# A change to a kernel

A Trainium2 kernel in raw Bass. Each change is traced through the code before it is run; then its result is given, and at the end why.

## The inputs

From the reference program:

~~~python
D_MODEL = 1024
BATCH = 1
SEQ = 512
DEPTH = 1
MIX_WIDTH = D_MODEL
POOL_WIDTH = D_MODEL // 4
POOL_WINDOWS = (2, 4, 8, 16)
POOL_GROUP = POOL_WIDTH // len(POOL_WINDOWS)
HEAD_DIM = 64
ATTN_WIDTH = MIX_WIDTH - POOL_WIDTH
N_HEADS = ATTN_WIDTH // HEAD_DIM
DILATED_CONFIGS = ((128, 1), (512, 4), (2048, 16))
BLOCK = 128
ROPE_THETA = 10000.0
IN_WIDTH = POOL_WIDTH + 3 * ATTN_WIDTH
_FF_RAW = -(-8 * D_MODEL // 3)
D_FF = ((_FF_RAW + 255) // 256) * 256
EPS = 1e-6
DEPTH_2 = 2
CHUNK = 64
N_MIXERS = 2
RET_HEADS = 4
RET_QK_DIM = 256
RET_V_DIM = 512
RET_IN = 2 * RET_HEADS * RET_QK_DIM + 2 * RET_HEADS * RET_V_DIM
SB_HEADS = 16
SB_HEAD_DIM = D_MODEL // SB_HEADS
SB_QBLOCK = 128
FFN_HIDDEN = -(-(8 * D_MODEL) // (3 * 256)) * 256
N_RET = (DEPTH_2 + 1) // 2
N_SB = DEPTH_2 // 2
_drawn_inputs = setup_inputs
def setup_inputs(seed=0):
    out = dict(first_inputs(seed))
    for name, value in second_inputs(seed + 1).items():
        if name != "x":
            out[name + "_2"] = value
    return out
def setup_inputs(seed=0):
    import zlib
    import numpy as np
    out = dict(_drawn_inputs(seed))
    spreads = {}
    factors = {'mix_norm_2': 3.348,
     'ffn_norm_2': 4.622,
     'ret_out_norm_2': 7.667,
     'sb_q_norm_2': 99.496,
     'sb_k_norm_2': 99.315}
    for name, (base, spread) in spreads.items():
        noise = np.random.default_rng([zlib.crc32(name.encode()), seed]).standard_normal(out[name].shape)
        drawn = base * np.exp(spread * noise) if base else spread * noise
        out[name] = __import__('jax').numpy.asarray(drawn.astype(out[name].dtype))
    for name, factor in factors.items():
        out[name] = (out[name] * factor).astype(out[name].dtype)
    return out
~~~

## The kernel

This version passes the check below. Parts that the changes do not touch are left out, as marked.

~~~python
from contextlib import ExitStack
import numpy as np
import concourse.bass as bass
from concourse import mybir
P = 128
T = 512
D = 1024
DC = D // P
FF = 2816
FC = FF // P
HALF = FC // 2
NS = 8
NC = FC - NS
PRO = 4
EARLY = NS + NC - 2
POOL_TILES = 2
PAIRS1 = 6
RET_H, RET_QT, RET_VT = 4, 2, 4
# ... lines 19 to 27 left out
U_ATTN = U_POOL + POOL_TILES
U_OUT1 = U_ATTN + 3 * PAIRS1
U_FFN1 = U_OUT1 + DC
U_DOWN1 = U_FFN1 + 2 * NC
U_RET = U_DOWN1 + 2 * DC
RET_UNITS = 2 * RET_QT + 2 * RET_VT
U_RETO = U_RET + RET_H * RET_UNITS
U_FFN2 = U_RETO + 2 * DC
U_DOWN2 = U_FFN2 + 2 * NC
U_SB = U_DOWN2 + 2 * DC
U_OUT3 = U_SB + 3 * PAIRS3
U_FFN3 = U_OUT3 + DC
U_DOWN3 = U_FFN3 + 2 * NC
U_END = U_DOWN3 + 2 * DC
STRETCHES = [(U_DOWN1, DC, False), (2 * DC, HALF, True), (U_DOWN2 - U_RET, DC, False), (2 * DC, HALF, True),
# ... lines 43 to 51 left out
T_AT = [0, 512, 1024, 896]
# ... lines 53 to 57 left out
class Unit:
    def __init__(self, first, i=0, step=0):
        assert step % 2 == 0
        self.s = first % 2
        self.m = i * (step // 2) + first // 2 if step else first // 2
        self.first = first
    def __add__(self, n):
        u = Unit(self.first + n)
        u.m = self.m + ((self.first + n) // 2 - self.first // 2)
        return u
    @property
    def index(self):
        return self.m * 2 + self.s
class Steps:
    def __init__(self, eng, sem):
        self.eng, self.sem, self.base, self.n, self.start = eng, sem, 0, 0, 0
    def at(self, index, per, but=0):
        self.n = 0
        self.base = index * per + (self.start - but)
    def end(self, count=None):
# ... lines 78 to 84 left out
def build(nc, ins, out_t):
    ctx = ExitStack()
    with ctx:
# ... lines 88 to 91 left out
        def sem(name):
            return ctx.enter_context(nc.semaphore(name))
# ... lines 94 to 97 left out
        HH = sb("HH", [P, DC, T], F32R)
        HL = sb("HL", [P, DC, T], F32R)
        RAW = [sb(f"RAW{s}", [P, HALF, P]) for s in range(2)]
        WH = [sb(f"WH{s}", [P, HALF, P], F32R) for s in range(2)]
        WL = [sb(f"WL{s}", [P, HALF, P], F32R) for s in range(2)]
        RB = sb("RB", [P, T])
        ACC = sb("ACC", [P, T])
        SQ = scratch([(f"SQ{s}", [P, T]) for s in range(2)])
# ... lines 106 to 116 left out
        SH7, SL7, TH, HD, _, S3, TL, R = scratch([
# ... lines 118 to 134 left out
        def place(u, chunks=DC):
            if isinstance(u.m, int) and u.index in OWN:
                return OWN[u.index]
            if isinstance(u.m, int) and u.index == 4:
                return RAW7[:], WH[0][:, 0:DC, :], WL[0][:, 0:DC, :]
            return tuple(t[u.s][:, 0:chunks, :] for t in (RAW, WH, WL))
# ... lines 141 to 156 left out
        _, QL, KL, SL, VL = scratch([
            ("UP_TO_QT2", [P, 35 * T]), ("QL", [P, RET_QT, T], F32R), ("KL", [P, RET_QT, T], F32R),
            ("SL", [P, WIDE], F32R), ("VL", [P, TB, T], F32R)])
        _, VH, _, QH, KH = scratch([
# ... lines 161 to 174 left out
        U_LAST = U_OUT3 + 2
        MASK, V3, SQ3 = ACC, SQ[0], SQ[1]
        GS, US, CW = ACC, SQ[0], SQ[1][:, 0:T // 2]
# ... lines 178 to 187 left out
        B = [ctx.enter_context(nc.psum_tensor(f"B{n}", [P, T], F32)) for n in range(8)]
        s_raw = [sem(f"raw_landed{s}") for s in range(2)]
        s_hi = sem("weights_hi")
        s_lo = sem("weights_lo")
        s_hi_used = sem("weights_hi_used")
        s_unit = sem("unit_done")
# ... lines 194 to 226 left out
        s_gate = sem("gate_scaled")
        s_silu = sem("silu_done")
        s_up = sem("up_scaled")
        s_hidden = sem("hidden_done")
        t_landed_1 = sem("seven_gate_blocks_landed")
        t_landed_2 = sem("seven_up_blocks_landed")
        t_b22 = sem("seven_input_block_scaled")
        t_difference = sem("seven_input_difference")
        t_input = sem("seven_input_sum")
        t_input_hi = sem("seven_input_sum_hi")
        t_input_lo = sem("seven_input_sum_lo")
        t_sum = sem("seven_weight_sum")
        t_hi = sem("seven_weight_hi")
        t_lo = sem("seven_weight_lo")
# ... lines 241 to 249 stand in the diff
        s_m = sem("mixed_ready")
        s_dve = sem("vector_steps")
        s_act = sem("scalar_steps")
        def gain(base, c):
            return GAINS[:, bass.ds(c + base, 1)]
        def wait_unit(eng, u):
            eng.wait_ge(s_unit, u.index + 1)
        def split_hi(act, u, chunks):
            if not chunks:
                return
            raw, wh, _ = place(u, chunks)
            act.wait_ge(s_raw[u.s], u.m * 16 + 16)
            if isinstance(u.m, int) and u.index in OWN:
                act.wait_ge(s_unit, OWN_FREE[u.index])
            elif not (isinstance(u.m, int) and u.index < 2):
                act.wait_ge(s_hi_used, u.index + 1 - back(u))
            if isinstance(u.m, int) and u.index == 4:
                act.wait_ge(s_lo, 3)
            act.copy(wh, raw).then_inc(s_hi, 1)
        def use_unit(pe, u, bank, chunks, xh, xl, k0=0, start=True, stop=True, before=None):
            if before is not None:
                start_unit(pe, u, bank, chunks, xh, xl, before, k0, start)
                finish_unit(pe, u, bank, chunks, xh, xl, before, k0, stop)
                return
            high_part(pe, u, bank, chunks, xh, xl, k0, start)
            low_part(pe, u, bank, chunks, xh, k0, stop)
        def high_part(pe, u, bank, chunks, xh, xl, k0=0, start=True, halfway=None, at=DC // 2):
            wh = WH[u.s]
            pe.wait_ge(s_hi, u.index + 1)
# ... lines 279 to 284 left out
        def low_part(pe, u, bank, chunks, xh, k0=0, stop=True):
            wl = WL[u.s]
            pe.wait_ge(s_lo, u.index + 1)
# ... lines 288 to 290 left out
            mm.then_inc(s_unit, 1)
        def start_unit(pe, u, bank, chunks, xh, xl, before, k0=0, start=True):
            wh, wl, lag = WH[u.s], WL[u.s], 2
            pe.wait_ge(s_hi, u.index + 1)
# ... lines 295 to 303 left out
        def some_chunks(pe, u, bank, which, xh, xl, before, weights=None):
            wh, wl = weights or (WH[u.s], WL[u.s])
# ... lines 306 to 313 left out
        def finish_unit(pe, u, bank, chunks, xh, xl, before, k0=0, stop=True, weights=None):
# ... lines 315 to 320 left out
        FIRST, SECOND = slice(0, T // 2), slice(T // 2, T)
        Q1, Q2, Q7, Q6, Q5, Q3, Q4 = (slice(4 * n, 4 * n + 4) for n in range(7))
        Q12 = slice(0, 8)
        T1, T2, T3, T4 = (slice(4 * n, 4 * n + 4) for n in range(4))
        LANDED_1 = SUMS7[:, Q12, :]
        A11, A12 = SUMS7[:, Q1, :], SUMS7[:, Q2, :]
        A21, A22 = R[:, 0:4, :], R[:, 4:8, :]
# ... lines 328 to 418 left out
        def _(sp):
# ... lines 420 to 427 left out
            for count, chunks, large in STRETCHES:
# ... lines 429 to 465 left out
                if first == U_SB:
                    with sp.Fori(start, (U_LAST - U_SB) // 2) as i:
# ... lines 468 to 470 left out
                    sp.wait_ge(s_raw[0], Unit(U_LAST - 2).m * 16 + 16)
                    sp.dma_start(RAW4[:], stream[at[large] + U_LAST - U_SB]).then_inc(s_raw[0], 16)
                    load_unit(Unit(U_LAST + 1), stream[at[large] + U_LAST + 1 - U_SB], chunks)
                    start = (U_LAST - U_SB) // 2 + 1
                if start < count // 2:
                    with sp.Fori(start, count // 2) as i:
                        for n in range(2):
                            load_unit(Unit(first + n, i, 2), stream[i * 2 + (at[large] + n)], chunks)
                first += count
                at[large] += count
# ... lines 481 to 484 left out
            sp.dma_start(out_t[:, DC - 1, SECOND], X[:, DC - 1, SECOND]).then_inc(s_out, 16)
            sp.wait_ge(s_out, 16 * DC + 16)
        @block.gpsimd
        def _(pool):
            def split_lo(u, chunks):
                raw, wh, wl = place(u, chunks)
                pool.wait_ge(s_hi, u.index + 1)
                if not (isinstance(u.m, int) and (u.index < 2 or u.index in OWN)):
                    pool.wait_ge(s_unit, u.index + 1 - back(u))
                pool.tensor_tensor(wl, raw, wh.bitcast(F32), ALU.subtract).then_inc(s_lo, 1)
            pool.memset(RB[:], 0.0).then_inc(s_warm, 1)
            pool.memset(UP[:], 0.0).then_inc(a_zero, 1)
# ... lines 497 to 506 stand in the diff
                    split_lo(Unit(1), chunks)
                    pool.wait_ge(s_sq_used, DC)
                    for n in range(2, 6):
                        split_lo(Unit(n), chunks)
                    start = 3
                if first in (U_OUT1 + 6, U_DOWN1 + 14, U_RET):
                    for n in range(count):
                        if first + n < U_RET + 4 and first == U_RET:
                            continue
                        if first + n == U_RET + 4:
                            pool.wait_ge(s_sq_used, 8 * 4 + 8)
                            pool.wait_ge(s_lo, Unit(U_RET + 4).index)
                        split_lo(Unit(first + n), chunks)
                    start = count // 2
                if first == U_SB + 2:
                    pool.wait_ge(b_sql, 1)
                    split_lo(Unit(U_SB + 2), chunks)
                    pool.wait_ge(b_qk, 2)
                    split_lo(Unit(U_SB + 3), chunks)
                    start = 1
                if first == U_LAST:
                    pool.wait_ge(s_hi, Unit(U_LAST).index + 1)
                    pool.wait_ge(b_z, 8 * PAIRS3)
                    pool.wait_ge(b_lo, 2 * PAIRS3)
                    pool.tensor_tensor(WL4[:], RAW4[:], WH4[:].bitcast(F32), ALU.subtract).then_inc(s_lo, 1)
                    split_lo(Unit(U_LAST + 1), chunks)
                    start = 1
                if start < count // 2:
                    with pool.Fori(start, count // 2) as i:
# ... lines 536 to 539 left out
        def _(pe):
# ... lines 541 to 551 left out
            def last_by_halves(n, t, units, chunks, xh, xl, banks, means):
                outs = [(B[b][:, 0:T // 2], half) for b, half in zip(banks, (FIRST, SECOND))]
                mean_first, mean_second = (B[b][:, 0:T // 2] for b in means)
                for u in units[:-1]:
                    _, wh, wl = place(u, chunks)
# ... lines 557 to 568 left out
                _, wh, wl = place(u, chunks)
# ... lines 570 to 601 left out
            def first_units_after_post(u0, which, n, mean):
                units = [(B[bank], *place(Unit(u0 + k))[1:]) for k, bank in enumerate((2, 3, 4))]
                pe.wait_ge(s_hi, Unit(u0 + 2).index + 1)
                pe.wait_ge(s_lo, Unit(u0 + 2).index + 1)
# ... lines 606 to 615 left out
                for c in range(BY_HALVES):
                    chunk(c, FIRST, lambda: pe.wait_ge(f_h_hi, c + 1), lambda: pe.wait_ge(f_h, c + 1), first=(c == 0))
                for c in range(DC - 2):
                    chunk(c, SECOND if c < BY_HALVES else slice(0, T), lambda: pe.wait_ge(s_h_hi, 8 * which + c + 1),
# ... lines 620 to 624 left out
                for bank, wh, _ in units:
                    pe.matmul(bank[:], wh[:, DC - 2, :], HL[:, DC - 2, :], start=False, stop=False)
                pe.wait_ge(s_h, 8 * which + DC)
                for bank, wh, _ in units:
                    pe.matmul(bank[:], wh[:, DC - 1, :], HH[:, DC - 1, :], start=False, stop=False)
                    pe.matmul(bank[:], wh[:, DC - 1, :], HL[:, DC - 1, :], start=False, stop=False).then_inc(s_hi_used, 1)
                for bank, _, wl in units:
                    pe.matmul(bank[:], wl[:, DC - 2, :], HH[:, DC - 2, :], start=False, stop=False)
                    pe.matmul(bank[:], wl[:, DC - 1, :], HH[:, DC - 1, :], start=False, stop=True).then_inc(s_unit, 1)
            def ffn(f, u0, before, n=None):
                def pair(i, before=None):
                    if before is None:
                        pe.wait_ge(s_gate, i + NC * f)
                    use_unit(pe, Unit(u0, i, 2), B[0][:], DC, HH, HL, before=before)
                    if before is not None and n is not None:
                        mean_of_sum(n)
                    if before is None:
                        pe.wait_ge(s_up, i + NC * f)
                    use_unit(pe, Unit(u0 + 1, i, 2), B[1][:], DC, HH, HL)
                if before is None:
                    pe.wait_ge(s_taken, 8)
                    use_unit(pe, Unit(u0 + 3), B[5][:], DC, HH, HL)
                    high_part(pe, Unit(u0 + 4), B[0][:], DC, HH, HL, halfway=lambda: mean_of_sum(n), at=5)
                    low_part(pe, Unit(u0 + 4), B[0][:], DC, HH)
                    use_unit(pe, Unit(u0 + 5), B[1][:], DC, HH, HL)
                    pe.wait_ge(s_gate, 1)
                    use_unit(pe, Unit(u0 + 6), B[2][:], DC, HH, HL)
                    pe.wait_ge(s_up, 1)
# ... lines 653 to 660 stand in the diff
                        pe.matmul(bank, wh, xh[:, rows.start + c, cols], start=(start and c == 0), stop=False,
                                  skip_group_check=True)
                        pe.matmul(bank, wh, xl[:, rows.start + c, cols], start=False, stop=False,
                                  skip_group_check=True)
                        mm = pe.matmul(bank, wl, xh[:, rows.start + c, cols], start=False, stop=(c == 3),
                                       skip_group_check=True)
                    mm.then_inc(t_product, 1)
                a, b, c_ = B[4][:, FIRST], B[5][:, FIRST], B[6][:, FIRST]
                upper, lower, every = slice(0, 4), slice(4, 8), slice(0, T // 2)
                lo0, bank0 = 6 * NS * f, (4 * NS + 4) * f
                def seven(i):
                    gate, up = Unit(u0 + 2 * PRO, i, 2), Unit(u0 + 2 * PRO + 1, i, 2)
                    pe.wait_ge(t_lo, i * 6 + (lo0 + 1))
                    pe.wait_ge(t_bank, i * 4 + (bank0 + 3))
                    product(Q1, HH, HL, upper, FIRST, a, start=True)
                    product(Q2, HH, HL, lower, FIRST, b, start=True)
                    pe.wait_ge(t_lo, i * 6 + (lo0 + 2))
                    pe.wait_ge(t_bank, i * 4 + (bank0 + 4))
# ... lines 679 to 700 stand in the diff
                    pair(i)
            def last_output(o, u0, chunks, xh, xl):
                whole, u = 4, Unit(u0 + 2 * DC - 1)
                pe.wait_ge(s_taken, 8 * o + DC - 2)
                use_unit(pe, Unit(u.index - 1), B[1][:], chunks, xh, xl, stop=False)
                high_part(pe, u, B[1][:], chunks, xh, xl, k0=chunks, start=False)
                wl = WL[u.s]
                pe.wait_ge(s_lo, u.index + 1)
                for c in range(whole):
                    pe.matmul(B[1][:], wl[:, c, :], xh[:, chunks + c, :], start=False, stop=False)
                for c in range(whole, chunks):
                    mm = pe.matmul(B[1][:, FIRST], wl[:, c, :], xh[:, chunks + c, FIRST], start=False, stop=(c == chunks - 1))
                mm.then_inc(e_first, 1)
                for c in range(whole, chunks):
                    mm = pe.matmul(B[6][:, SECOND], wl[:, c, :], xh[:, chunks + c, SECOND], start=(c == whole),
                                   stop=(c == chunks - 1))
                mm.then_inc(s_unit, 1)
            def outputs(o, u0, per, chunks, xh, xl, before, started=0, halves=None, last=False):
                def two(i, before=None, back=1, banks=2):
                    for b in range(banks):
                        if before is None:
                            pe.wait_ge(s_taken, i * 2 + (8 * o + b - back))
                        for q in range(per):
                            use_unit(pe, Unit(u0 + per * b + q, i, 2 * per), B[b][:], chunks, xh, xl,
# ... lines 725 to 864 left out
            def first_unit(u, bank):
                for c in range(DC + 2):
# ... lines 867 to 872 left out
                    if c < DC:
                        pe.wait_ge(s_h, c + 1)
                        pe.matmul(bank, WH[u.s][:, c, :], HH[:, c, :], start=(c == 0), stop=False)
                        hi = pe.matmul(bank, WH[u.s][:, c, :], HL[:, c, :], start=False, stop=False)
# ... lines 877 to 901 left out
            def ret_head(h, first):
# ... lines 903 to 906 left out
                def project_v(n):
                    u = unit(n)
                    pe.wait_ge(s_hi, u.index + 1)
                    if first:
                        for k in range(2):
# ... lines 912 to 919 left out
                            if n == 2 or k == 1:
                                pe.wait_ge(s_lo, u.index + 1)
                                for kl in (k,) if n == 2 else range(2):
                                    cl = 2 * n + kl
                                    wl = WL[u.s][:, RET_VT * kl:RET_VT * (kl + 1), :]
# ... lines 925 to 930 left out
                    for k in range(2):
                        c = 2 * n + k
                        wh, wl = (w[u.s][:, RET_VT * k:RET_VT * (k + 1), :] for w in (WH, WL))
# ... lines 934 to 941 left out
                def first_v():
                    def chunk(c, blocks, ready_hi, ready, done=False):
# ... lines 944 to 946 left out
                        wh, wl = (w[u.s][:, RET_VT * (c % 2):RET_VT * (c % 2 + 1), :] for w in (WH, WL))
# ... lines 948 to 969 left out
                def values(d, bank):
                    for sb_ in range(TB):
                        out = B[bank][:, P * sb_:T]
                        vh, vl = (v[:, sb_, P * d:P * d + P] for v in (VH, VL))
                        wh, wl = (w[:, T_AT[sb_]:T_AT[sb_] + t_width(sb_)] for w in (SH, SL))
# ... lines 975 to 1069 left out
            def stick_stage(j, jp, a, ap):
# ... lines 1071 to 1085 left out
                def later(h):
# ... lines 1087 to 1089 left out
                    def add(weights, bank, o, at, w, start=False, stop=False, parts=(SPH, SPL)):
# ... lines 1091 to 1205 left out
        def _(act):
# ... lines 1207 to 1221 left out
            def ffn(f, u0, chunks_after, ahead=()):
                g_ffn = (G_FFN1, G_FFN2, G_FFN3)[f]
                group0 = NS * f
                def silu(i):
                    act.wait_ge(s_gate, i + (NC * f + 1))
                    act.activation(SG[:], G1[:], ACT.Silu).then_inc(s_silu, 1)
                def pair(i, chunks, splits=None, between=None):
                    first, second = (Unit(u0 + 2, i, 2), Unit(u0 + 3, i, 2)) if splits is None else splits
                    if first is not None:
                        split_hi(act, first, chunks)
                    silu(i)
                    if between is not None:
                        between()
                    if second is not None:
                        split_hi(act, second, chunks)
# ... lines 1237 to 1240 left out
                def input_sums_hi():
                    for n, form in enumerate((T3, T2, T4)):
                        act.wait_ge(t_input, 12 * f + 4 * n + 4)
                        act.copy(TH[:, form, :], TSUM[:, form, :]).then_inc(t_input_hi, 1)
# ... lines 1245 to 1247 left out
                def load(group):
                    act.dma_start(LANDED_1, blocks[group * 2]).then_inc(t_landed_1, 16)
                    act.dma_start(R[:], blocks[group * 2 + 1]).then_inc(t_landed_2, 16)
                def weight_hi(form, src):
                    act.copy(SH7[:, form, :], src).then_inc(t_hi, 1)
                def singles_hi(i):
                    act.wait_ge(t_landed_1, i * 16 + 16 * (group0 + 1))
                    weight_hi(Q12, LANDED_1)
                def sum_7_hi(i):
                    act.wait_ge(t_sum, i * 4 + (4 * group0 + 1))
                    weight_hi(Q7, SUMS7[:, Q7, :])
                def sum_6_hi(i):
                    act.wait_ge(t_sum, i * 4 + (4 * group0 + 2))
                    weight_hi(Q6, SUMS7[:, Q6, :])
                def sum_5_hi(i):
                    act.wait_ge(t_sum, i * 4 + (4 * group0 + 4))
                    weight_hi(Q5, SUMS7[:, Q5, :])
                def sum_3_hi(i):
                    act.wait_ge(t_sum, i * 4 + (4 * group0 + 3))
                    weight_hi(Q3, S3[:])
                def single_4_hi(i):
                    act.wait_ge(t_landed_2, i * 16 + 16 * (group0 + 1))
                    weight_hi(Q4, A22)
                def products_done(i, n):
# ... lines 1272 to 1298 stand in the diff
                    if t < NS:
                        act.wait_ge(t_hidden, group0 + t + 1)
                    else:
                        act.wait_ge(s_hidden, NC * f + t - NS + 1)
                    act.copy(MH[:, t, :], HD[:, t, :]).then_inc(s_m_hi, 1)
                def some_hidden(tiles):
                    for t in tiles:
                        hidden_hi(t)
                act.preload_act_table(ACT.Silu)
# ... lines 1308 to 1328 stand in the diff
                        c = i * 2 + b
                        splits = range(per)
                        if begun and per == 2 and b == 0:
                            splits = (1,)
                        elif begun and per == 1:
                            splits = (1,)
                        elif ahead:
                            splits = (1,) if b == 0 else ()
                        for q in splits:
                            split_hi(act, Unit(u0 + per * b + q + 2, i, 2 * per),
# ... lines 1339 to 1346 left out
                if begun and per == 1:
                    two(1, chunks, ahead=True)
                with act.Fori((2 if per == 1 else 1) if begun else 0, DC // 2 - 1) as i:
                    two(i, chunks)
                two(DC // 2 - 1, chunks_after)
            def outputs_post(o, n, u0, per, chunks, gain_post, ahead, behind):
                def take_square(c, b, u):
                    act.wait_ge(s_unit, u.index + 1)
# ... lines 1355 to 1409 left out
            blocks = ins["w_seven"].rearrange("u p (c n) -> u p c n", c=DC)
# ... lines 1411 to 1531 left out
            def ret_head(h):
# ... lines 1533 to 1552 left out
                def silu(d):
                    act.wait_ge(r_g, h * RET_VT + d + 1)
                    act.activation(SG2[:, d, :], (TA if d % 2 == 0 else TC)[:], ACT.Silu).then_inc(r_sg, 1)
# ... lines 1556 to 1604 left out
            def stick_stage(j, jp, a, ap):
# ... lines 1606 to 1637 left out
                def weights(h):
                    hd = a * 2 + h
                    if j is None:
                        for n, (_, _, at, w) in enumerate(LATER_PIECES[h]):
                            act.wait_ge(b_arg, hd * 3 + n + 1)
                            ins_ = act.activation(LG[:, h, at:at + w], LG[:, h, at:at + w], ACT.Exp)
                        ins_.then_inc(b_w, 1)
                        return
                    act.wait_ge(b_arg, hd * 3 + 3)
                    act.activation(LG[:, h, :], LG[:, h, :], ACT.Exp).then_inc(b_w, 1)
# ... lines 1648 to 1732 left out
        def _(dve):
# ... lines 1734 to 1749 left out
            def ffn(f, u0, banks=()):
                g_ffn = (G_FFN1, G_FFN2, G_FFN3)[f]
                group0 = NS * f
                def gate_scaled(i, gate):
                    wait_unit(dve, Unit(u0, i, 2))
                    dve.tensor_tensor(G1[:], gate, RB[:], ALU.mult).then_inc(s_gate, 1)
                def up_and_hidden(i, up):
                    wait_unit(dve, Unit(u0 + 1, i, 2))
                    dve.tensor_tensor(U1[:], up, RB[:], ALU.mult).then_inc(s_up, 1)
                    dve.wait_ge(s_silu, i + (NC * f + 1))
                    dve.wait_ge(s_up, i + (NC * f + 1))
                    dve.tensor_tensor(HD[:, i + NS, :], SG[:], U1[:], ALU.mult).then_inc(s_hidden, 1)
                    dve.wait_ge(s_hidden, i + (NC * f + 1))
                def pair(i, gate, up):
                    gate_scaled(i, gate)
                    up_and_hidden(i, up)
                def input_sums():
                    d1, t2, t3, t4 = (TSUM[:, form, :] for form in (T1, T2, T3, T4))
                    b22 = TB22
                    dve.tensor_tensor(d1, X[:, 0:4, SECOND], X[:, 0:4, FIRST], ALU.subtract).then_inc(t_difference, 1)
                    for c in range(4):
                        dve.wait_ge(t_b22, 4 * f + c + 1)
                        dve.scalar_tensor_tensor(out=t3[:, c, :], in0=X[:, c, SECOND], scalar=gain(g_ffn, c),
                                                 in1=b22[:, c, :], op0=ALU.mult,
                                                 op1=ALU.subtract).then_inc(t_input, 1)
                    dve.wait_ge(t_difference, f + 1)
                    for c in range(4):
                        dve.scalar_tensor_tensor(out=t2[:, c, :], in0=d1[:, c, :], scalar=gain(g_ffn, c),
                                                 in1=b22[:, c, :], op0=ALU.mult,
                                                 op1=ALU.subtract).then_inc(t_input, 1)
                    for c in range(4):
                        dve.wait_ge(t_input, 12 * f + 4 + c + 1)
                        dve.scalar_tensor_tensor(out=t4[:, c, :], in0=X[:, 4 + c, FIRST], scalar=gain(g_ffn, 4 + c),
                                                 in1=t2[:, c, :], op0=ALU.mult, op1=ALU.add).then_inc(t_input, 1)
                def input_sums_lo():
                    for n, form in enumerate((T3, T2, T4)):
                        dve.wait_ge(t_input_hi, 4 * f + n + 1)
                        dve.tensor_tensor(TL[:, form, :], TSUM[:, form, :], TH[:, form, :].bitcast(F32),
                                          ALU.subtract).then_inc(t_input_lo, 1)
                    dve.wait_ge(t_input_hi, 4 * f + 4)
                    for c in range(4):
                        mm = dve.scalar_tensor_tensor(out=TL[:, c, :], in0=TSUM[:, c, :],
                                                      scalar=gain(g_ffn, c), in1=TH[:, c, :].bitcast(F32),
                                                      op0=ALU.mult, op1=ALU.subtract)
                    mm.then_inc(t_input_lo, 1)
                s7, s6, s5 = (SUMS7[:, form, :] for form in (Q7, Q6, Q5))
                def sum_7(i):
                    dve.wait_ge(t_landed_1, i * 16 + 16 * (group0 + 1))
                    dve.wait_ge(t_landed_2, i * 16 + 16 * (group0 + 1))
                    dve.tensor_tensor(s7, A11, A21, ALU.add).then_inc(t_sum, 1)
                def sum_6(i):
                    dve.wait_ge(t_sum, i * 4 + (4 * group0 + 1))
                    dve.tensor_tensor(s6, s7, A22, ALU.add).then_inc(t_sum, 1)
                def sum_3(i):
                    dve.wait_ge(t_sum, i * 4 + (4 * group0 + 2))
                    dve.tensor_tensor(S3[:], s6, A12, ALU.add).then_inc(t_sum, 1)
                def minus_sum_5():
                    dve.scalar_tensor_tensor(out=s5, in0=A21, scalar=-1.0, in1=A22, op0=ALU.mult,
                                             op1=ALU.subtract).then_inc(t_sum, 1)
                def lo(i, n, form, x):
                    dve.wait_ge(t_hi, i * 6 + (6 * group0 + n))
                    dve.tensor_tensor(SL7[:, form, :], x, SH7[:, form, :].bitcast(F32),
                                      ALU.subtract).then_inc(t_lo, 1)
                def low_singles(i):
                    dve.wait_ge(t_sum, i * 4 + (4 * group0 + 3))
# ... lines 1815 to 1829 stand in the diff
                        sum_7(ahead)
# ... lines 1831 to 1848 stand in the diff
                    dve.tensor_tensor(US[:, FIRST], c_, CW, ALU.subtract).then_inc(t_bank, 1)
                    dve.wait_ge(t_bank, i * 4 + ((4 * NS + 4) * f + 8))
                    dve.tensor_tensor(US[:], US[:], RB[:], ALU.mult).then_inc(t_up_scaled, 1)
                    dve.wait_ge(t_silu, i + (group0 + 1))
# ... lines 1853 to 1862 stand in the diff
                                      ALU.subtract).then_inc(s_m, 1)
# ... lines 1864 to 1901 stand in the diff
                        c = i * 2 + b
                        if not post:
                            wait_unit(dve, Unit(u0 + (2 + b if by_halves else per * b + per - 1), i, 2 * per))
                            dve.tensor_tensor(X[:, c, :], X[:, c, :], B[banks[b]][:], ALU.add).then_inc(s_taken, 1)
                        if n is not None:
                            add_square(n, c, b)
                        if g is not None:
                            dve.wait_ge(s_taken, c + (8 * o + 1))
# ... lines 1910 to 1912 left out
                def update(c, bank):
                    wait_unit(dve, Unit(u0 + c))
                    dve.tensor_tensor(X[:, c, :], X[:, c, :], B[bank][:], ALU.add).then_inc(s_taken, 1)
# ... lines 1916 to 1928 left out
                if last:
                    wait_unit(dve, Unit(u0 + per * (DC - 1) - 1))
                    dve.tensor_tensor(X[:, DC - 2, :], X[:, DC - 2, :], B[0][:], ALU.add).then_inc(s_taken, 1)
                    dve.wait_ge(e_first, 1)
                    dve.tensor_tensor(X[:, DC - 1, FIRST], X[:, DC - 1, FIRST], B[1][:, FIRST], ALU.add).then_inc(e_taken, 1)
                    dve.tensor_tensor(X[:, DC - 1, SECOND], X[:, DC - 1, SECOND], B[1][:, SECOND], ALU.add).then_inc(e_part, 1)
                    dve.wait_ge(e_part, 1)
                    wait_unit(dve, Unit(u0 + per * DC - 1))
                    dve.tensor_tensor(X[:, DC - 1, SECOND], X[:, DC - 1, SECOND], B[6][:, SECOND], ALU.add).then_inc(s_taken, 1)
                if post:
                    add_square(n, DC - 2, 0)
            def sum_lo(n):
                dve.wait_ge(s_sum_hi, MEANS[n] - 1)
                dve.tensor_tensor(ACCL[:], ACC[:], ACCH[:].bitcast(F32), ALU.subtract).then_inc(s_sum_lo, 1)
# ... lines 1943 to 1950 left out
            def weights_lo(u):
                raw, wh, wl = place(u)
# ... lines 1953 to 1956 left out
            def after_post(t, base, which, g, n, root, lows={}):
# ... lines 1958 to 1961 left out
                def lo(c, half, done):
                    dve.scalar_tensor_tensor(out=HL[:, c, half], in0=X[:, c, half], scalar=gain(g, c),
                                             in1=HH[:, c, half].bitcast(F32), op0=ALU.mult,
                                             op1=ALU.subtract).then_inc(done, 1)
# ... lines 1966 to 2157 left out
                    copy_probs(1)
                if j is not None:
                    scale_v()
                else:
                    mixed_lo(a)
            attn_stage(0, None)
            for j in range(1, PAIRS1):
                attn_stage(j, j - 1)
            attn_stage(None, PAIRS1 - 1)
            outputs(0, 1, U_OUT1, 1, True)
            after_post(0, 0, 1, G_FFN1, 2, 1)
            rnorm(2)
            ffn(0, U_FFN1, ((2, 3), (4, 5), (0, 1), (2, 3)))
            outputs(1, 3, U_DOWN1, 2, True)
            weights_lo(Unit(U_RET))
            weights_lo(Unit(U_RET + 1))
            after_post(1, DC, 2, G_MIX2, 4, 3, lows={4: U_RET + 2, 7: U_RET + 3})
            rnorm(4)
            dve.wait_ge(r_tab, 32)
            dve.tensor_tensor(CS2[:], CS2[:], RB[:], ALU.mult).then_inc(r_cs, 1)
            dve.tensor_tensor(SN2[:], SN2[:], RB[:], ALU.mult).then_inc(r_cs, 1)
            dve.wait_ge(r_cs, 2)
            RET_STEPS = 2 * 3 + RET_VT
            def ret_tail(h):
                if not isinstance(h, int):
                    dve.wait_ge(r_sum_hi, h + 1)
                    dve.tensor_tensor(ACCL[:], ACC[:], ACCH[:].bitcast(F32), ALU.subtract).then_inc(r_sum_lo, 1)
                dve.wait_ge(r_ro, h + 1)
                for d in range(RET_VT):
                    dve.wait_ge(r_oc, h * RET_VT + d + 1)
                    steps.done(dve.scalar_tensor_tensor(out=O2[:, d, :], in0=O2[:, d, :],
                                                        scalar=gain(G_RET, h * RET_VT + d), in1=ACC[:],
                                                        op0=ALU.mult, op1=ALU.mult))
                    dve.wait_ge(r_sg, h * RET_VT + d + 1)
                    steps.wait()
                    dve.tensor_tensor(O2[:, d, :], O2[:, d, :], SG2[:, d, :], ALU.mult).then_inc(r_p, 1)
                    if d:
                        lo(h, d - 1)
                lo(h, RET_VT - 1)
            def ret_head(h):
                first = isinstance(h, int) and h == 0
                steps.at(h, RET_STEPS, 0 if first else RET_VT)
                def unit(n):
                    return Unit(U_RET + n, h, RET_UNITS)
                def rotate(n, dst):
# ... lines 2203 to 2209 left out
                    dve.tensor_tensor(dst[:, 0, :], TA[:], TC[:], ALU.subtract).then_inc(r_qk, 1)
                    dve.wait_ge(r_qk, h * 4 + 2 * n + 1)
                    dve.tensor_tensor(TA[:], x2, CS2[:], ALU.mult).then_inc(r_taken, 2)
                    dve.wait_ge(r_taken, h * TAKEN + (2 * n + 2))
                    dve.tensor_tensor(dst[:, 1, :], dst[:, 1, :], TA[:], ALU.add).then_inc(r_qk, 1)
                    dve.wait_ge(r_qk, h * 4 + 2 * n + 2)
                def qk_lo(n):
                    lo_, x, hi = ((QL, QT2, QH), (KL, KT2, KH))[n]
# ... lines 2218 to 2264 left out
            def lo(h, d):
                t = h * RET_VT + d
                dve.wait_ge(s_m_hi, t + (M_BASE[2] + 1))
                dve.wait_ge(r_p, t + 1)
                dve.tensor_tensor(M2L[:, t, :], O2[:, d, :], M2H[:, t, :].bitcast(F32), ALU.subtract).then_inc(s_m, 1)
# ... lines 2270 to 2454 left out
def layout(i):
# ... lines 2456 to 2466 left out
    ffn = [unit_tiles(i["ffn_w_in_2"][n]) for n in range(2)]
# ... lines 2468 to 2498 left out
def kernel(**inputs):
# ... lines 2500 to 2504 left out
    ins = {k.removeprefix("in_"): nc.dram_tensor(k, a.shape, mybir.dt.from_np(a.dtype), kind="ExternalInput").ap()
# ... lines 2506 to 2511 left out
~~~

## The check

Each version is built for the chip and then run in the instruction-level simulator with its race detector on. The run must end, and the outputs must be finite and agree with the reference within bounds. A version can fail by a data race, a semaphore race, a deadlock, NaN or inf, wrong values, a read of memory that it has not written, or a refusal by the build. The simulator fills memory that was never written with NaN and refuses most reads of bytes that still belong to an earlier tile.

## Change 1, to the kernel above

~~~diff
--- before.py
+++ after.py
@@ -241,9 +241,10 @@
         t_product = sem("seven_product_done")
         t_bank = sem("seven_bank_read")
         t_kept = sem("seven_partial_kept")
-        t_c11 = sem("seven_gate_first_half")
+        t_second = sem("seven_second_product_kept")
+        t_seventh = sem("seven_seventh_product_kept")
+        t_first_half = sem("seven_gate_first_half_scaled")
         t_silu = sem("seven_silu_done")
-        t_up = sem("seven_up_added")
         t_up_scaled = sem("seven_up_scaled")
         t_hidden = sem("seven_hidden_done")
         s_m_hi = sem("mixed_hi")
@@ -497,10 +498,16 @@
             pool.memset(WA[:], 0.0).then_inc(a_zero, 1)
             pool.memset(WB[:], 0.0).then_inc(a_zero, 1)
             first = 0
-            cuts = [(U_OUT1 + 6, DC), (U_FFN1 + 4 - U_OUT1 - 6, DC), (U_DOWN1 - U_FFN1 - 4, DC), (14, HALF), (2, HALF), (6, DC)]
-            stretches = cuts + [(STRETCHES[2][0] - 6, DC), (U_SB - U_DOWN2, HALF), (2, DC), (U_LAST - U_SB - 2, DC),
-                                (U_DOWN3 - U_LAST, DC), (U_END - U_DOWN3, HALF)]
+            by_vector = 2 * NC - 4
+            cuts = [(U_OUT1 + 6, DC), (U_FFN1 + 4 - U_OUT1 - 6, DC), (by_vector, 0), (14, HALF), (2, HALF), (6, DC)]
+            stretches = cuts + [(U_FFN2 + 4 - U_RET - 6, DC), (by_vector, 0), (U_SB - U_DOWN2, HALF), (2, DC),
+                                (U_LAST - U_SB - 2, DC), (U_FFN3 + 4 - U_LAST, DC), (by_vector, 0),
+                                (U_END - U_DOWN3, HALF)]
             for count, chunks in stretches:
+                if not chunks:
+                    first += count
+                    pool.wait_ge(s_lo, first)
+                    continue
                 start = 0
                 if first == 0:
                     pool.wait_ge(s_h, DC)
@@ -653,8 +660,12 @@
                     use_unit(pe, Unit(u0 + 7), B[3][:], DC, HH, HL)
                 else:
                     pair(0, before)
-                    for n in range(1, PRO):
-                        pair(n)
+                    pe.wait_ge(s_gate, NC * f + 1)
+                    for n, bank in ((1, 2), (2, 4), (3, 0)):
+                        if n == 3:
+                            pe.wait_ge(s_up, NC * f + 1)
+                        use_unit(pe, Unit(u0 + 2 * n), B[bank][:], DC, HH, HL)
+                        use_unit(pe, Unit(u0 + 2 * n + 1), B[bank + 1][:], DC, HH, HL)
                 def product(form, xh, xl, rows, cols, bank, start=False):
                     for c in range(4):
                         wh, wl = SH7[:, form.start + c, :], SL7[:, form.start + c, :]
@@ -679,22 +690,21 @@
                     product(Q7, TH, TL, T3, every, c_, start=True)
                     pe.wait_ge(s_gate, i + (NC * f + PRO))
                     high_part(pe, gate, B[0][:], DC, HH, HL)
-                    pe.wait_ge(t_lo, i * 6 + (lo0 + 3))
+                    pe.wait_ge(t_lo, i * 6 + (lo0 + 5))
                     pe.wait_ge(t_bank, i * 4 + (bank0 + 5))
                     product(Q6, TH, TL, T2, every, a)
                     low_part(pe, gate, B[0][:], DC, HH)
-                    pe.wait_ge(t_lo, i * 6 + (lo0 + 4))
+                    pe.wait_ge(t_lo, i * 6 + (lo0 + 6))
                     pe.wait_ge(t_kept, i + (NS * f + 1))
                     product(Q5, TH, TL, T1, every, a)
                     pe.wait_ge(s_up, i + (NC * f + PRO))
                     high_part(pe, up, B[1][:], DC, HH, HL)
-                    pe.wait_ge(t_lo, i * 6 + (lo0 + 5))
                     pe.wait_ge(t_bank, i * 4 + (bank0 + 6))
                     product(Q3, HH, HL, lower, SECOND, a)
-                    pe.wait_ge(t_lo, i * 6 + (lo0 + 6))
                     product(Q4, TH, TL, T4, every, c_)
                     low_part(pe, up, B[1][:], DC, HH)
                 pe.wait_ge(t_input_lo, 4 * (f + 1))
+                pe.wait_ge(s_up, NC * f + PRO - 1)
                 with pe.Fori(0, NS) as i:
                     seven(i)
                 with pe.Fori(PRO + NS, NC) as i:
@@ -1272,27 +1282,32 @@
                     act.wait_ge(t_product, i * 7 + (7 * group0 + n))
                 def seven(i, produce=True):
                     ahead = i + 1
+                    act.wait_ge(t_lo, i * 6 + (6 * group0 + 3))
                     if produce:
-                        products_done(i, 2)
-                        act.wait_ge(t_lo, i * 6 + 6 * (group0 + 1))
-                        load(i + (group0 + 1))
+                        act.dma_start(R[:], blocks[i * 2 + (2 * group0 + 3)]).then_inc(t_landed_2, 16)
+                    products_done(i, 2)
+                    act.copy(GS[:, FIRST], B[5][:, FIRST]).then_inc(t_second, 1)
+                    if produce:
+                        act.dma_start(LANDED_1, blocks[i * 2 + (2 * group0 + 2)]).then_inc(t_landed_1, 16)
+                    products_done(i, 3)
+                    act.copy(US[:, SECOND], B[6][:, FIRST]).then_inc(t_seventh, 1)
                     split_hi(act, Unit(u0 + 2 * PRO + 2, i, 2), DC)
-                    if produce:
-                        singles_hi(ahead)
                     products_done(i, 4)
                     act.copy(CW, B[4][:, FIRST]).then_inc(t_kept, 1)
                     if produce:
+                        singles_hi(ahead)
                         sum_7_hi(ahead)
                     silu(i + PRO)
                     if produce:
                         sum_6_hi(ahead)
                         sum_5_hi(ahead)
                     split_hi(act, Unit(u0 + 2 * PRO + 3, i, 2), DC)
+                    if produce:
+                        products_done(i, 6)
+                        sum_3_hi(ahead)
                     act.wait_ge(t_bank, i * 4 + ((4 * NS + 4) * f + 7))
                     act.activation(GS[:], GS[:], ACT.Silu).then_inc(t_silu, 1)
                     if produce:
-                        products_done(i, 6)
-                        sum_3_hi(ahead)
                         products_done(i, 7)
                         single_4_hi(ahead)
                 def hidden_hi(t):
@@ -1308,21 +1323,25 @@
                 splits = list(ahead) + [None] * (PRO - len(ahead))
                 pair(0, DC, splits[0])
                 input_block()
+                load(group0)
                 pair(1, DC, splits[1])
-                load(group0)
                 input_sums_hi()
                 pair(2, DC, splits[2])
-                for hi in (singles_hi, sum_7_hi, sum_6_hi, sum_5_hi, sum_3_hi, single_4_hi):
+                singles_hi(0)
+                split_hi(act, Unit(u0 + 2, 3, 2), DC)
+                for hi in (sum_7_hi, sum_6_hi, sum_5_hi, sum_3_hi, single_4_hi):
                     hi(0)
-                pair(3, DC, splits[3])
+                silu(3)
+                split_hi(act, Unit(u0 + 3, 3, 2), DC)
                 with act.Fori(0, NS - 1) as i:
                     seven(i)
                 seven(NS - 1, produce=False)
                 products_done(NS - 1, 7)
-                pair(NC - 2, DC, between=lambda: some_hidden(range(0, 10)))
-                some_hidden(range(10, 14))
-                pair(NC - 1, chunks_after, between=lambda: some_hidden(range(14, EARLY)))
-                some_hidden(range(EARLY, FC))
+                some_hidden(range(0, 3))
+                pair(NC - 2, DC, between=lambda: some_hidden(range(3, 9)))
+                some_hidden(range(9, 13))
+                pair(NC - 1, chunks_after, between=lambda: some_hidden(range(13, 19)))
+                some_hidden(range(19, FC))
             def outputs(o, n, u0, per, chunks, chunks_after, gain_next=None, begun=False):
                 def two(i, after, begun=False, ahead=False):
                     for b in range(2):
@@ -1815,15 +1834,25 @@
                     lo(i, 1, Q12, LANDED_1)
                 def products_done(i, n):
                     dve.wait_ge(t_product, i * 7 + (7 * group0 + n))
-                a, b, c_ = B[4][:, FIRST], B[5][:, FIRST], B[6][:, FIRST]
+                a, c_ = B[4][:, FIRST], B[6][:, FIRST]
+                def weights(u):
+                    dve.wait_ge(s_hi, u.index + 1)
+                    dve.wait_ge(s_unit, u.index - 1)
+                    raw, wh, wl = place(u)
+                    dve.tensor_tensor(wl, raw, wh.bitcast(F32), ALU.subtract).then_inc(s_lo, 1)
                 def seven(i, produce=True):
                     ahead = i + 1
-                    products_done(i, 2)
-                    dve.tensor_copy(GS[:, FIRST], a).then_inc(t_c11, 1)
-                    dve.wait_ge(t_c11, i * 2 + (2 * group0 + 1))
-                    dve.tensor_tensor(GS[:, FIRST], GS[:, FIRST], b, ALU.add).then_inc(t_bank, 1)
+                    lo(i, 6, Q4, A22)
+                    lo(i, 5, Q3, S3[:])
+                    up_and_hidden(i + (PRO - 1), B[1][:])
+                    dve.wait_ge(t_second, i + (group0 + 1))
+                    dve.tensor_tensor(GS[:, FIRST], GS[:, FIRST], a, ALU.add).then_inc(t_bank, 1)
+                    lo(i, 3, Q6, s6)
+                    weights(Unit(u0 + 2 * PRO, i, 2))
                     dve.wait_ge(t_bank, i * 4 + ((4 * NS + 4) * f + 5))
-                    dve.tensor_tensor(GS[:, FIRST], GS[:, FIRST], RB[:, FIRST], ALU.mult).then_inc(t_c11, 1)
+                    dve.tensor_tensor(GS[:, FIRST], GS[:, FIRST], RB[:, FIRST], ALU.mult).then_inc(t_first_half, 1)
+                    lo(i, 4, Q5, s5)
+                    weights(Unit(u0 + 2 * PRO + 1, i, 2))
                     if produce:
                         products_done(i, 3)
                         dve.wait_ge(t_lo, i * 6 + 6 * (group0 + 1))
@@ -1831,18 +1860,15 @@
                         products_done(i, 4)
                         sum_6(ahead)
                         sum_3(ahead)
+                    gate_scaled(i + PRO, B[0][:])
+                    if produce:
                         low_singles(ahead)
-                        lo(ahead, 2, Q7, s7)
-                    gate_scaled(i + PRO, B[0][:])
                     products_done(i, 5)
-                    dve.wait_ge(t_kept, i + (group0 + 1))
-                    dve.tensor_copy(US[:, SECOND], c_).then_inc(t_up, 1)
-                    dve.wait_ge(t_up, i + (group0 + 1))
+                    dve.wait_ge(t_seventh, i + (group0 + 1))
                     dve.tensor_tensor(US[:, SECOND], US[:, SECOND], a, ALU.subtract).then_inc(t_bank, 1)
                     if produce:
                         minus_sum_5()
-                        lo(ahead, 3, Q6, s6)
-                        lo(ahead, 4, Q5, s5)
+                        lo(ahead, 2, Q7, s7)
                     products_done(i, 6)
                     dve.tensor_tensor(GS[:, SECOND], a, RB[:, SECOND], ALU.mult).then_inc(t_bank, 1)
                     products_done(i, 7)
@@ -1853,10 +1879,6 @@
                     dve.wait_ge(t_up_scaled, i + (group0 + 1))
                     dve.tensor_tensor(HD[:, i, :], GS[:], US[:], ALU.mult).then_inc(t_hidden, 1)
                     dve.wait_ge(t_hidden, i + (group0 + 1))
-                    up_and_hidden(i + PRO, B[1][:])
-                    if produce:
-                        lo(ahead, 5, Q3, S3[:])
-                        lo(ahead, 6, Q4, A22)
                 def hidden_lo(t):
                     dve.wait_ge(s_m_hi, M_BASE[[1, 3, 5][f]] + t + 1)
                     dve.tensor_tensor(ML[:, t, :], HD[:, t, :], MH[:, t, :].bitcast(F32),
@@ -1864,38 +1886,50 @@
                 def some_hidden(tiles):
                     for t in tiles:
                         hidden_lo(t)
-                banks = list(banks) + [(0, 1)] * (PRO - len(banks))
-                def opening_pair(n):
-                    gate, up = banks[n]
-                    pair(n, B[gate][:], B[up][:])
-                opening_pair(0)
+                banks = banks or ((0, 1), (2, 3), (4, 5), (0, 1))
+                def opening_gate(n):
+                    gate_scaled(n, B[banks[n][0]][:])
+                def opening_up(n):
+                    up_and_hidden(n, B[banks[n][1]][:])
+                opening_gate(0)
+                opening_up(0)
                 input_sums()
-                opening_pair(1)
+                opening_gate(1)
+                dve.wait_ge(s_lo, u0 + 4)
+                weights(Unit(u0 + 4))
+                opening_up(1)
+                weights(Unit(u0 + 5))
                 input_sums_lo()
-                opening_pair(2)
+                opening_gate(2)
+                weights(Unit(u0 + 6))
+                opening_up(2)
+                dve.sem_inc(t_bank, 4)
                 sum_7(0)
                 sum_6(0)
                 sum_3(0)
                 minus_sum_5()
+                weights(Unit(u0 + 7))
                 low_singles(0)
                 lo(0, 2, Q7, s7)
-                lo(0, 3, Q6, s6)
-                lo(0, 4, Q5, s5)
-                lo(0, 5, Q3, S3[:])
-                lo(0, 6, Q4, A22)
-                opening_pair(3)
-                dve.sem_inc(t_bank, 4)
+                opening_gate(3)
                 with dve.Fori(0, NS - 1) as i:
                     seven(i)
                 seven(NS - 1, produce=False)
+                end = u0 + 2 * (NC - 2)
+                weights(Unit(end))
+                up_and_hidden(NC - 3, B[1][:])
+                weights(Unit(end + 1))
+                some_hidden(range(0, 5))
                 gate_scaled(NC - 2, B[0][:])
-                some_hidden(range(0, 5))
+                weights(Unit(end + 2))
+                some_hidden(range(5, 9))
                 up_and_hidden(NC - 2, B[1][:])
-                some_hidden(range(5, 14))
+                weights(Unit(end + 3))
+                some_hidden(range(9, 12))
                 gate_scaled(NC - 1, B[0][:])
-                some_hidden(range(14, 18))
+                some_hidden(range(12, 19))
                 up_and_hidden(NC - 1, B[1][:])
-                some_hidden(range(18, FC))
+                some_hidden(range(19, FC))
             def outputs(o, n, u0, per, post, which=None, g=None, by_halves=False, third=None, last=False):
                 def two(i, banks=(0, 1)):
                     for b in range(2):
~~~

### Trace

1. Hunks in order.
   - Semaphores: `t_c11` and `t_up` go; `t_second`, `t_seventh` and `t_first_half` come.
   - gpsimd: 24 units of each FFN (`by_vector = 2 * NC - 4`) leave `split_lo`, replaced by `pool.wait_ge(s_lo, first)`.
   - PE opening, `else` branch: pairs 1, 2, 3 go to banks 2/3, 4/5, 0/1.
   - PE `seven`: `t_lo` thresholds change, and `s_up` is waited for before the loop.
   - ACT `seven`: R and LANDED_1 loads are split; ACT reads B5 into GS and B6 into US; the hi order moves.
   - ACT opening and tail: `load(group0)` is earlier, splits of pair 3 are spread, hidden ranges change.
   - DVE `seven`: a new `weights`, Q6/Q5/Q3/Q4 lows moved to the next trip, `up_and_hidden(i + (PRO - 1), B[1][:])` at the top.
   - DVE opening and tail: `opening_gate`/`opening_up`, and eight `weights` calls.

2. Are all 24 low parts made, once each? The opening makes u0+4..u0+7. `seven` makes u0+8+2i and u0+9+2i: u0+8, 9 at i=0; u0+14, 15 at i=3; u0+22, 23 at i=7. The tail makes `end`..`end+3`, that is u0+24..27. The sum is 4+16+4 = 24.
   DVE first waits `s_lo, u0 + 4`, so gpsimd's increments are finished. gpsimd resumes only at `s_lo >= first`, after DVE's last one. Each handover of `s_lo` is ordered.
   `dve.wait_ge(s_unit, u.index - 1)` covers unit u-2, the last reader of that WL slot.

3. Does `t_lo` still name the right forms? DVE's order for group i is Q12, Q7, Q4, Q3, Q6, Q5. PE wants 1 for Q1/Q2, 2 for Q7, 5 for Q6 and 6 for Q5, and 6 also covers Q3 and Q4. ACT's `t_hi` order stays Q12, Q7, Q6, Q5, Q3, Q4, which agrees with the n passed to each `lo`. The counts agree on trips 0, 3 and 7.

4. May R be reloaded at `t_lo` 3? Readers are sum_7, sum_6, minus_sum_5, ACT's Q4 copy and lo Q4. lo Q4 is the third increment and waits for `t_hi` 6; ACT's Q5 copy waited for `t_sum` 4. All readers are behind it. The row is 2(i+group0+1)+1 = 2i+2·group0+3, as written.
   LANDED_1 waits for product 2, which waited for the Q12 low; `low_singles` itself waited for `t_sum` 3. The row 2i+2·group0+2 is right.

5. Can ACT's write of `GS[:, FIRST]` hit GS while DVE still forms `HD[:, i-1]`? Product 2 alone would permit it. ACT's unconditional `t_lo` wait for 3 is met by `lo(i, 6, Q4, A22)`, issued after `dve.wait_ge(t_hidden, ...)` of the previous trip. That also covers US and CW.

6. PSUM in `seven`. ACT reads B5 after product 2, and DVE waits `t_second` before `t_bank` 5, so the next Q2 write is behind it. ACT reads B6 after product 3; DVE waits `t_seventh` before `t_bank` 6, and PE waits for 6 before Q4 goes onto B6. B4: DVE reads before 5, ACT before `t_kept`, DVE before 6. Each next product waits for the matching count. PSUM-to-SBUF copies on ACT are legal and all operands are fp32.

7. SH7/SL7 reuse: singles and Q7 hi follow product 4. Q6 hi follows product 4 too. Q5 hi follows `t_sum` 4, behind product 5. Q3 follows 6 and Q4 follows 7. The lows of Q12 follow product 4 and Q7's follows product 5. The others come in the next trip behind product 7.

8. Deadlock at the opening? `weights(u0+4)` needs ACT's split of u0+4 and units up to u0+2. `weights(u0+6)` comes after gate 2. ACT splits u0+6 after the input sums, which DVE has already made. `weights(u0+7)` follows up 2 and needs the split after silu(2). Gate 3 needs unit u0+6, whose low is done. ACT's silu(3) comes after all six hi copies, so lo(0,6) is met.
   In the steady state PE's up unit waits `s_up` i+4, raised at the top of `seven(i)` and needing unit u0+7+2i. At the tail ACT has split u0+24 and u0+25 in seven(7). Hidden tile 18 needs `s_hidden` 11, met by pair 10, and tile 19 needs pair 11, issued first in the tail. No cycle is seen.

9. Which bank holds each opening pair? In the `else` branch pairs 1, 2, 3 are in (2,3), (4,5), (0,1), equal to the default `banks`. DVE's top-of-trip read at i=0 is `up_and_hidden(3, B[1][:])`, and B1 is right there.
   The other branch, `before is None`, is unchanged: u0+3 to B5, u0+4 to B0, u0+5 to B1, u0+6 to B2, and `use_unit(pe, Unit(u0 + 7), B[3][:], ...)`. Its DVE partner is `ffn(0, U_FFN1, ((2, 3), (4, 5), (0, 1), (2, 3)))`, giving pair 3 gate B2 and up B3.

10. Does anything read B3 for pair 3 in FFN 0? `opening_gate(3)` reads B2 properly. The old `opening_pair(3)` read B3; the new opening has no `opening_up(3)`. The only up step for pair 3 is in `seven(0)`, with the literal B1. It waits for unit u0+7, which wrote B3.
    Could B1 have been refilled? The next writer, the up unit u0+9, waits `pe.wait_ge(s_up, i + (NC * f + PRO))`, 4 at i=0, and that fourth increment is this very read. So B1 certainly holds unit u0+5, pair 2's up.
    Hence `HD[:, 11, :]` = silu(gate 3) · up 2. It is finite, ordered, and wrong on every schedule.

11. Size: one of 22 hidden tiles, 128 of 2816 columns, pairs unrelated factors. Its contribution to every output of FFN 0 is replaced by something of the same scale, far above split-precision error, and it enters the residual X read by later layers.

12. Remaining: the `else` opening waits `s_gate` 1 before bank 2 and `s_up` 1 before bank 0, and `pe.wait_ge(s_up, NC * f + PRO - 1)` frees B4/B5 before `seven`. The earlier `load(group0)` depends on scratch overlays whose lines are left out, so nothing is concluded there.

13. Weighing: ordering, counts and handovers close in the printed lines. The certain fault is the fixed `B[1][:]` on trip 0 of the first FFN against a result in B3. The possible overlay fault stays unseen. The forecast is a run that ends with finite but wrong outputs.

Verdict before the run: it gives wrong values (chance of passing: 4 in 100).

### Result

The version deadlocked.

~~~text
DeadlockException: Deadlock detected!
simulate(): machine quiescent with 15 timeline(s) still parked — deadlock:
  Core 0: DVE waits for ACT, ACT waits for DVE.
  The program has branches, so an instruction said to be still to come may never run.
  Core 0: DVE is stuck at I-10021 (TensorTensor, kernel.py:1884): mixed_
~~~

## Trying a fix

The message parks DVE on line 1884, the `ML` subtraction in `hidden_lo`, behind a semaphore cut at `mixed_`, which is `s_m_hi`. In the new tail ACT raises `s_m_hi` for tiles 0 to 2, then enters `pair(NC - 2, ...)`. There `silu` waits for `s_gate` of pair `NC - 2`, and tiles 3 to 8 come only in `between`. DVE runs `some_hidden(range(0, 5))` before `gate_scaled(NC - 2, ...)`, so tile 3 waits for ACT while ACT waits for that gate. The changed ranges set this off. DVE must stop at tile 2 before the gate; cutting its list there matches ACT's printed order and leaves ACT alone. Behind it stands the fault of steps 9 and 10: `seven(0)` reads `B[1]` while unit u0+7 of FFN 0 is in `B[3]`. Pair 2's up can take `B[3]` after `s_up` 1, leaving `B[1]` to u0+7.

~~~diff
--- before.py
+++ after.py
@@ -654,9 +654,9 @@
                     high_part(pe, Unit(u0 + 4), B[0][:], DC, HH, HL, halfway=lambda: mean_of_sum(n), at=5)
                     low_part(pe, Unit(u0 + 4), B[0][:], DC, HH)
-                    use_unit(pe, Unit(u0 + 5), B[1][:], DC, HH, HL)
+                    pe.wait_ge(s_up, 1)
+                    use_unit(pe, Unit(u0 + 5), B[3][:], DC, HH, HL)
                     pe.wait_ge(s_gate, 1)
                     use_unit(pe, Unit(u0 + 6), B[2][:], DC, HH, HL)
-                    pe.wait_ge(s_up, 1)
-                    use_unit(pe, Unit(u0 + 7), B[3][:], DC, HH, HL)
+                    use_unit(pe, Unit(u0 + 7), B[1][:], DC, HH, HL)
                 else:
                     pair(0, before)
@@ -1920,8 +1920,8 @@
                 up_and_hidden(NC - 3, B[1][:])
                 weights(Unit(end + 1))
-                some_hidden(range(0, 5))
+                some_hidden(range(0, 3))
                 gate_scaled(NC - 2, B[0][:])
                 weights(Unit(end + 2))
-                some_hidden(range(5, 9))
+                some_hidden(range(3, 9))
                 up_and_hidden(NC - 2, B[1][:])
                 weights(Unit(end + 3))
@@ -2202,5 +2202,5 @@
             after_post(0, 0, 1, G_FFN1, 2, 1)
             rnorm(2)
-            ffn(0, U_FFN1, ((2, 3), (4, 5), (0, 1), (2, 3)))
+            ffn(0, U_FFN1, ((2, 3), (4, 5), (0, 3), (2, 1)))
             outputs(1, 3, U_DOWN1, 2, True)
             weights_lo(Unit(U_RET))
~~~

Tiles 0 to 2 need nothing of the gate, and tiles 3 to 8 follow it on both engines; the later ranges also agree. In FFN 0 the first up leaves `B[3]` before u0+5 enters, with RB coming from the mean inside u0+4, so the earlier wait closes no cycle. `B[1]` then holds what `seven(0)` reads, and `s_up` 4 guards its refill. The remaining risk is a race through left-out overlays, above all the earlier `load(group0)`. Chance of passing: 70 in 100.

The patched version passed the check.

The run confirms that the patched tail and the new bank layout end with right values; no run tested either hunk alone, and the patched version was not run on a chip. The patch cures both faults. It gives up the DVE's low parts of tiles 3 and 4 before `gate_scaled(NC - 2, B[0][:])`, and u0+5 now waits for `s_up` 1. "DVE must stop at tile 2" is too strong: ACT's first list could instead reach tile 4. That RB comes from the mean inside u0+4 rests on left-out lines.

## Why change 1 failed

An engine's stream stops at an unmet wait, so whatever the DVE demands before it raises a gate, ACT has to supply before it waits for that gate. The rule comes from the code. Before the change the DVE ran `gate_scaled(NC - 2, B[0][:])` ahead of its first hidden tile.

The second fault has its own rule: a semaphore count says that a unit is finished, not in which bank. Before the change `opening_pair(3)` took its bank from `banks`.

A chip would be harmed by the cycle: the Trainium skill's page on debugging hangs lists an unsatisfiable set of semaphore waits as a cause of hangs (not run).

The trace in hindsight. Step 8 went wrong. It treated the tail by asking whether the HD tiles were ready ("Hidden tile 18 needs `s_hidden` 11") and closed with "No cycle is seen". It never set ACT's list 0–3, `silu`, 3–9 beside the DVE's list 0–5, `gate_scaled`. In the first FFN, writing `s_m_hi` and `s_gate` at those two points shows the fourth hi copy wanted against three given, and gate 13 wanted against 12 given. Step 1 had only noted "hidden ranges change", and step 12 did not return to them.

Steps 9 and 10 found a second fault that the hang hid. No run showed its wrong values alone, but the printed lines bear it out. The patched version does not have it: u0+7 is written to `B[1][:]`, where `seven(0)` reads. Step 13 ranked this fault first, but wrong values can be compared only in a run that ends. Its sentence that "ordering, counts and handovers close in the printed lines" is false for the tail, and so is its forecast of a run that ends.

To carry over. When a change redistributes a per-tile copy and its per-tile consumer between two engines that also exchange another semaphore, write both engines' orders side by side. At each cut, compare the tiles produced with the tiles demanded before the other semaphore's increment.
